# A change to a kernel

A Trainium2 kernel in raw Bass. Each change is traced through the code before it is run; then its result is given, and at the end why.

## The inputs

From the reference program:

~~~python
D_MODEL = 1024
BATCH = 1
SEQ = 512
DEPTH = 2
DEC_BATCH = 8
DEC_SEQ = 8
PAST_LEN = 2048
PAGE_SIZE = 128
N_MIXERS = 2
N_ATTN_LAYERS = (DEPTH + 1) // 2
N_GLA_LAYERS = DEPTH // 2
EPS = 1e-6
WINDOW = 128
HEAD_DIM = 64
N_HEADS = D_MODEL // HEAD_DIM
N_KV_HEADS = 4
GROUP = N_HEADS // N_KV_HEADS
Q_DIM = N_HEADS * HEAD_DIM
KV_DIM = N_KV_HEADS * HEAD_DIM
GLA_HEADS = 4
GLA_DK = D_MODEL // 2
GLA_DV = D_MODEL
GLA_DK_HEAD = GLA_DK // GLA_HEADS
GLA_DV_HEAD = GLA_DV // GLA_HEADS
GLA_GATE_RANK = 16
GLA_GATE_NORMALIZER = 16.0
GLA_CHUNK = 64
GLA_IN_DIM = 2 * GLA_DK + 2 * GLA_DV + GLA_GATE_RANK
D_FF = -(-(8 * D_MODEL) // (3 * 256)) * 256
kernel_name = 'swa_gla_hybrid_decode_step'
_drawn_inputs = setup_inputs
def setup_inputs(seed: int = 0) -> dict:
    key = jax.random.key(seed)
    ks = jax.random.split(key, 18)
    f32 = jnp.float32
    nrm = lambda k, shape, scale: jax.random.normal(k, shape, f32) * scale
    return {
        'x_prompt': nrm(ks[0], (BATCH, SEQ, D_MODEL), 1.0),
        'x_sample': nrm(ks[1], (DEC_BATCH, DEC_SEQ, D_MODEL), 1.0),
        'cache_k': nrm(ks[2], (N_ATTN_LAYERS, DEC_BATCH, WINDOW, N_KV_HEADS, HEAD_DIM), 1.0),
        'cache_v': nrm(ks[3], (N_ATTN_LAYERS, DEC_BATCH, WINDOW, N_KV_HEADS, HEAD_DIM), 1.0),
        'state_gla': nrm(ks[4], (N_GLA_LAYERS, DEC_BATCH, GLA_HEADS, GLA_DK_HEAD, GLA_DV_HEAD), 1.0),
        'norm_mix': 1.0 + nrm(ks[5], (DEPTH, D_MODEL), 0.05),
        'norm_ffn': 1.0 + nrm(ks[6], (DEPTH, D_MODEL), 0.05),
        'norm_final': 1.0 + nrm(ks[7], (D_MODEL,), 0.05),
        'w_attn_in': nrm(ks[8], (N_ATTN_LAYERS, D_MODEL, Q_DIM + 2 * KV_DIM), D_MODEL ** -0.5),
        'w_attn_out': nrm(ks[9], (N_ATTN_LAYERS, Q_DIM, D_MODEL), Q_DIM ** -0.5),
        'attn_sinks': nrm(ks[10], (N_ATTN_LAYERS, N_HEADS), 0.5),
        'w_gla_in': nrm(ks[11], (N_GLA_LAYERS, D_MODEL, GLA_IN_DIM), D_MODEL ** -0.5),
        'w_gla_gate_up': nrm(ks[12], (N_GLA_LAYERS, GLA_GATE_RANK, GLA_DK), GLA_GATE_RANK ** -0.5),
        'b_gla_gate': nrm(ks[13], (N_GLA_LAYERS, GLA_DK), 0.1),
        'gla_out_norm': 1.0 + nrm(ks[14], (N_GLA_LAYERS, GLA_DV_HEAD), 0.05),
        'w_gla_out': nrm(ks[15], (N_GLA_LAYERS, GLA_DV, D_MODEL), GLA_DV ** -0.5),
        'w_ffn_in': nrm(ks[16], (DEPTH, D_MODEL, 2 * D_FF), D_MODEL ** -0.5),
        'w_ffn_out': nrm(ks[17], (DEPTH, D_FF, D_MODEL), D_FF ** -0.5),
    }
def setup_inputs(seed=0):
    import zlib
    import numpy as np
    out = dict(_drawn_inputs(seed))
    spreads = {}
    factors = {}
    for name, (base, spread) in spreads.items():
        noise = np.random.default_rng([zlib.crc32(name.encode()), seed]).standard_normal(out[name].shape)
        drawn = base * np.exp(spread * noise) if base else spread * noise
        out[name] = __import__('jax').numpy.asarray(drawn.astype(out[name].dtype))
    for name, factor in factors.items():
        out[name] = (out[name] * factor).astype(out[name].dtype)
    return out
~~~

## The kernel

This version passes the check below. Parts that the changes do not touch are left out, as marked.

~~~python
from contextlib import ExitStack
import numpy as np
import concourse.bass as bass
from concourse import mybir
F32 = mybir.dt.float32
FR = mybir.dt.float32r
BF16 = mybir.dt.bfloat16
U8 = mybir.dt.uint8
WIDTH = {F32: 4, FR: 4, BF16: 2, U8: 1}
ALU = mybir.AluOpType
ACT = mybir.ActivationFunctionType
P = 128
# ... lines 13 to 15 left out
NB, NT = 8, 8
NS_TOK = NB * NT
N = NP_TOK + NS_TOK
H = N // 2
NQB = NP_TOK // P
TT = NQB + 1
WIN = 128
HD = 64
NKV, GRP = 4, 4
CTX = WIN + NT
# ... lines 26 to 47 left out
        self.sem = sem
# ... lines 49 to 57 left out
class Chain:
    def __init__(self, eng, sem):
        self.eng, self.sem, self.n = eng, sem, 0
    def link(self, ins):
        self.n += 1
        ins.then_inc(self.sem, 1)
        self.eng.wait_ge(self.sem, self.n)
# ... lines 65 to 99 left out
def build(nc, io):
    with ExitStack() as es:
        def sem(name):
            return es.enter_context(nc.semaphore(name))
        arena = es.enter_context(nc.sbuf_tensor("arena", [P, 212800], U8))
        here = [16512]
        def at(name, off, shape, dt=F32):
# ... lines 107 to 123 left out
        ident = sb("ident", [P, P])
# ... lines 125 to 135 left out
        rd = sb("rd", [P, 2, 2])
        bm = sb("bm", [P, 4, NB])
# ... lines 138 to 140 left out
        km1 = sb("km1", [NS_TOK, NB])
# ... lines 142 to 153 left out
        QT = at("QT", r1, [P, 8, N])
        KT = at("KT", r1 + 18432, [P, 2, N])
        V = at("V", r1 + 23040, [P, TT, 256])
        OS = at("OS", r1 + 28160, [P, 2, 256])
        pn = at("pn", r1 + 30208, [P, 2, NB, NT])
        bias = at("bias", r2, [P, 16, 256])
        sbias = at("sbias", r2 + 16384, [P, 2, CTX])
        ktx = at("ktx", r2 + 17472, [P, 2, NB, CTX])
        PTs = at("PTs", r2 + 26176, [P, 2, 4, P])
        Vc = at("Vc", tail, [P, NB, 256])
        SC = at("SC", tail + 8192, [P, 2, 2, 260])
# ... lines 165 to 176 left out
        S = at("S", r2 + 11776, [P, NCH, DV])
        qm = at("qm", r2 + 19968, [P, NB, NB, NT])
        km = at("km", r2 + 22016, [NS_TOK, NB, P])
        og = at("og", r2 + 26112, [P, TT, DV])
        rz = at("rz", tail, [P, N])
        S0 = at("S0", tail + 2304, [P, NB, DV])
        cm = at("cm", tail + 10496, [P, 4 * P], U8)
        cms = at("cms", tail + 11008, [NS_TOK, NS_TOK], U8)
        eye8 = at("eye8", tail + 11072, [P, NB, NB])
        scanm = at("scanm", tail + 11328, [P, N], BF16)
        QS = sq
        gd = sq
        junk = acc
        ps = es.enter_context(nc.psum_tensor("ps", [P, 8, 512], F32))
        s_x = [sem(f"x_loaded{c}") for c in range(KC)]
        s_gain = sem("gains_loaded")
        s_const = sem("constants_loaded")
        s_attc = sem("attention_tables_loaded")
        s_glac = sem("gla_tables_loaded")
        s_out = sem("outputs_stored")
        arrived = [sem(f"weights_arrived{i}") for i in range(STAGE)]
        zeroed = sem("zero_written")
        hi_split = sem("weights_hi_split")
        act_split = sem("weights_hi_split_by_scalar")
        w_split = sem("weights_split")
        w_used = sem("blocks_done")
        x_new, sq_done, hi_done = sem("x_updated"), sem("squares_done"), sem("x_hi_done")
        acc_done, lo_done = sem("squares_added"), sem("x_lo_done")
        norm_mm, std_done, rbc_done = sem("norm_summed"), sem("rms_done"), sem("inv_rms_done")
        tile_read = Tally(sem("tile_read"), tiles_in_order())
        g_read, u_read = [sem("g_read0"), sem("g_read1")], [sem("u_read0"), sem("u_read1")]
        silu_done = [sem("silu_done0"), sem("silu_done1")]
        h_hi, h_lo = [sem("h_hi0"), sem("h_hi1")], [sem("h_lo0"), sem("h_lo1")]
        d_mul = [sem("down_scaled0"), sem("down_scaled1")]
# ... lines 211 to 219 stand in the diff
        gp = Tally(sem("gla_tensor"), gla_tensor_events())
        gv = Tally(sem("gla_vector"), gla_vector_events())
        ga = Tally(sem("gla_scalar"), gla_scalar_events())
        v_read = Tally(sem("v_tiles_read"), [(part, t) for part in range(3) for t in range(TT)])
        block = es.enter_context(nc.Block())
        def pair(b):
            return ps[:, b:b + 2, 0:H]
        def cols(t, c):
            return t[:, c, :].rearrange("p (a n) -> p a n", a=2)
        def halves(t):
            return t[:, :].rearrange("p (a n) -> p a n", a=2)
        @block.sync
        def _(sp):
            w = io["w_blocks"]
            sp.dma_start(wst[:, 0, :], w[0]).then_inc(arrived[0], 16)
            for n in range(1, STAGE):
                if n == 2:
                    for c in range(2, KC):
                        sp.dma_start(x[:, c, :], io["x"][:, c, :]).then_inc(s_x[c], 16)
                sp.dma_start(wst[:, n, :], w[n]).then_inc(arrived[n], 16)
                if n == 2:
                    consts = (("epsc", epsc), ("mean1", mean1), ("ident", ident), ("sinkp", sinkp), ("sinks", sinks),
                              ("bm", bm), ("bgate", bgate), ("gnorm", gnorm), ("wup", wup), ("km1", km1))
# ... lines 243 to 290 left out
        def _(pe):
            mm = nc.tensor.matmul
            def three(out, stat, mov, start, stop):
                mm(out, stat[0], mov[0], start=start, stop=False)
                mm(out, stat[0], mov[1], start=False, stop=False)
                return mm(out, stat[1], mov[0], start=False, stop=stop)
            def feature_block(b, slot, src, c0, nch, first, last, fresh=None, part=None):
                lo, hi = part or (0, nch)
                for c in range(lo, hi):
# ... lines 300 to 302 left out
                    for a in range(2):
                        s = slice(a * H, (a + 1) * H)
                        ins = three(ps[:, b + a, 0:H], (whi[:, slot, w], wlo[:, slot, w]),
                                    (src[0][:, c0 + c, s], src[1][:, c0 + c, s]),
# ... lines 307 to 314 left out
            def norm_sums(k, b, columns):
# ... lines 316 to 318 left out
                for a in range(2):
                    ins = mm(ps[:, b + a, 0:H], mean1[:, :], acc[:, a * H:(a + 1) * H], start=True, stop=True)
                if columns:
                    for t in range(TT):
                        m = min(P, N - t * P)
                        ins = mm(ps[0:m, 2, 2 * t:2 * t + 2], acc[:, t * P:t * P + m], mean1[:, 0:2],
# ... lines 325 to 334 left out
                            pe.wait_ge(lo_done, KC * fresh + k + 1)
                        if k == norm_before:
                            norm_sums(fresh, 0, True)
                        w = slice(c * width, (c + 1) * width)
                        for t in range(TT):
                            m = min(P, N - t * P)
                            tok = slice(t * P, t * P + m)
                            ins = three(ps[0:m, 3 + t, 0:width], (xhi[:, k, tok], xlo[:, k, tok]),
                                        (whi[:, n % RING, w], wlo[:, n % RING, w]), k == 0, k == KC - 1)
                    ins.then_inc(w_used, 1)
            v_blocks(B_V0, 2, 256, fresh=0, norm_before=KC - 1)
            pe.wait_ge(std_done, 1)
            tile(B_K, 0, xs)
            pe.wait_ge(v_read.sem, v_read[0, 0])
            tile(B_K + 1, 2, xs)
            tile(B_Q, 0, xs, before=("K", 0))
            pe.wait_ge(v_read.sem, v_read[0, TT - 1])
# ... lines 352 to 359 stand in the diff
                    k0 = (i - 1) * P if i else 0
# ... lines 361 to 367 stand in the diff
                    if s == 32:
                        pe.wait_ge(tile_read.sem, tile_read["Q", 7])
                        pe.wait_ge(s_ktx, 3)
                    q = slice(HD * e, HD * e + HD)
                    for b2 in range(2):
                        b = 2 * pb + b2
# ... lines 374 to 427 stand in the diff
                if n + 1 < 8:
                    blk = B_Q + n + 1
                    if i == 0:
                        pe.wait_ge(w_split, blk + 1)
                        pe.wait_ge(tile_read.sem, tile_read["Q", n])
                    ins = feature_block(0, blk % RING, xs, 0, KC, True, True, part=(2 * i, 2 * i + 2))
                    if i == NQB - 1:
                        ins.then_inc(w_used, 1)
                if s < 40:
                    scores(s)
                if 1 <= s < 41:
# ... lines 439 to 445 stand in the diff
                if m >= 2:
                    pe.wait_ge(x_new, m - 1)
                tile(B_O0 + m, 2 * (m % 2), hs)
            def ffn(l):
                k = 2 * l + 1
                pe.wait_ge(w_split, B_F1[l] + 1)
                pe.wait_ge(x_new, KC * k - 1)
                feature_block(0, B_F1[l] % RING, xs, 0, KC, True, True, fresh=k).then_inc(w_used, 1)
                norm_sums(k, 4, False)
                pe.wait_ge(w_split, B_F1[l] + 2)
                pe.wait_ge(x_new, KC * k)
                feature_block(2, (B_F1[l] + 1) % RING, xs, 0, KC, True, True).then_inc(w_used, 1)
                with pe.Fori(1, FC) as f:
                    for u in range(2):
                        pe.wait_ge(w_split, f * 2 + (B_F1[l] + u + 1))
                        pe.wait_ge([g_read, u_read][u][l], f)
                        feature_block(2 * u, (B_F1[l] + u) % RING, xs, 0, KC, True, True).then_inc(w_used, 1)
# ... lines 463 to 490 left out
            def gate_pre(h):
# ... lines 492 to 494 left out
                    pe.wait_ge(gv.sem, gv["on", h - 2] if h > 1 else gv["z", 0])
                for a in range(2):
                    ins = mm(ps[:, 4 + a, 0:H], wup[:, h, :], gd[0:RANK, a * H:(a + 1) * H], start=True, stop=True)
                ins.then_inc(gp.sem, gp.one("z", h))
            def scores_and_keys(h):
# ... lines 500 to 504 left out
                for t in range(NQB):
                    ts = slice(t * P, (t + 1) * P)
                    ins = mm(ps[:, 6, ts], k1[:, ts], q1[:, ts], start=True, stop=True)
                ins.then_inc(gp.sem, gp.one("at", h))
                mm(ps[0:NS_TOK, 7, 0:NS_TOK], k1[:, NP_TOK:N], q1[:, NP_TOK:N], start=True,
                   stop=True).then_inc(gp.sem, gp.one("ats", h))
                for t in range(NQB):
                    ts = slice(t * P, (t + 1) * P)
                    ins = mm(ps[:, 4, ts], k2[:, ts], ident[:, :], start=True, stop=True, is_transpose=True)
                ins.then_inc(gp.sem, gp.one("ke", h))
                mm(ps[0:NS_TOK, 5, 0:P], k2[:, NP_TOK:N], ident[:, :], start=True, stop=True,
                   is_transpose=True).then_inc(gp.sem, gp.one("kes", h))
            def state_updates(h):
                pe.wait_ge(ga.sem, ga["ke", h])
                pe.wait_ge(gv.sem, gv["ats", h])
                for u, (b, c) in enumerate(((6, 0), (7, 1), (4, 4), (5, 5))):
                    for i in range(2):
                        r = slice(CH * (c % 2), CH * (c % 2) + CH)
                        ins = mm(ps[:, b, i * DV:(i + 1) * DV], ke[r, (c + 2 * i) // 2, :],
                                 VG[r, (c + 2 * i) // 2, h * DV:(h + 1) * DV], start=True, stop=True)
                    ins.then_inc(gp.sem, gp.one(f"u{u}", h))
            def outputs(h):
                pe.wait_ge(gv.sem, gv["sb", h])
                for o in range(2):
                    for i in range(2):
                        t = 2 * o + i
                        out = slice(i * DV, (i + 1) * DV)
                        mm(ps[:, 6 + o, out], AT[:, t, :], VG[:, t, h * DV:(h + 1) * DV], start=True,
                           stop=False, skip_group_check=True)
                        for c in (2 * t, 2 * t + 1):
                            if c:
                                r = slice(CH * (c % 2), CH * (c % 2) + CH)
                                ins = mm(ps[r, 6 + o, out], q2[:, c * CH:(c + 1) * CH], S[:, c - 1, :],
# ... lines 538 to 541 left out
                mm(ps[0:NS_TOK, 4, 0:DV], AT[0:NS_TOK, NQB, 0:NS_TOK],
                   VG[0:NS_TOK, NQB, h * DV:(h + 1) * DV], start=True, stop=False)
                for b in range(NB):
                    ins = mm(ps[0:NS_TOK, 4, 0:DV], qm[:, b, :, :], S0[:, b, :], start=False,
                             stop=(b == NB - 1))
                ins.then_inc(gp.sem, gp.one("os", h))
            def sequence_updates(h):
                pe.wait_ge(gv.sem, gv["km", h])
                for i, b in enumerate((5, 6, 7, 4)):
                    if i == 1:
                        pe.wait_ge(ga.sem, ga["og", h])
                    for e in range(2):
                        ins = mm(ps[:, b, e * DV:(e + 1) * DV], km[:, 2 * i + e, :],
                                 VG[0:NS_TOK, NQB, h * DV:(h + 1) * DV], start=True, stop=True)
                    ins.then_inc(gp.sem, gp.one(f"v{i}", h))
            def turn_outputs(h):
                pe.wait_ge(gv.sem, gv["on", h])
                for d in range(2):
                    for t in range(NQB):
                        ins = mm(ps[:, 6 + d, t * P:(t + 1) * P], og[:, t, d * P:(d + 1) * P], ident[:, :],
                                 start=True, stop=True, is_transpose=True)
                    ins.then_inc(gp.sem, gp.one(f"y{d}", h))
                for d in range(2):
                    ins = mm(ps[:, 5, YS + d * NS_TOK:YS + (d + 1) * NS_TOK], og[0:NS_TOK, NQB, d * P:(d + 1) * P],
                             ident[0:NS_TOK, 0:NS_TOK], start=True, stop=True, is_transpose=True)
# ... lines 567 to 571 left out
            def project_out(m, c0, c1):
                if c0 == 0:
# ... lines 574 to 576 left out
                ins = feature_block(2 * m, (B_O1 + m) % RING, hs, 0, KC, True, True, part=(c0, c1))
# ... lines 578 to 612 left out
        def _(dve):
            chain = Chain(dve, v_chain)
            tt, ts, stt = nc.vector.tensor_tensor, nc.vector.tensor_scalar, nc.vector.scalar_tensor_tensor
# ... lines 616 to 621 left out
            def prepare(k, m, first=False):
                if k < 4:
                    dve.wait_ge(hi_done, m + (KC * k + 1))
                    stt(chunk(xlo, m), chunk(x, m), gain(k, m), raw(chunk(xhi, m)), ALU.mult,
# ... lines 626 to 631 left out
                else:
                    dve.wait_ge(acc_done, m + KC * k)
                    tt(acc[:, :], acc[:, :], sq[:, :], ALU.add).then_inc(acc_done, 1)
            def inv_rms(k, columns):
                dve.wait_ge(std_done, k + 1)
                ins = nc.vector.reciprocal(rbc[:, :], std[:, :])
                if columns:
                    nc.vector.reciprocal(rcol[:, 0:NQB], scol[:, 0:NQB])
                    ins = nc.vector.reciprocal(rcol[0:NS_TOK, NQB:TT], scol[0:NS_TOK, NQB:TT])
                ins.then_inc(rbc_done, 1)
                dve.wait_ge(rbc_done, k + 1)
            def read_values(part, last_block, dst, c0, width):
                dve.wait_ge(w_used, last_block + 1)
                for t in range(TT):
                    m = min(P, N - t * P)
                    ts(dst[0:m, t, c0:c0 + width], ps[0:m, 3 + t, 0:width], rcol[0:m, t:t + 1], None,
                       ALU.mult).then_inc(v_read.sem, v_read.one(part, t))
            def read_tile(key, n, b, dst, scale=None):
                dve.wait_ge(w_used, n + 1)
                ins = (tt(dst, pair(b), halves(rbc), ALU.mult) if scale is None else
                       stt(dst, pair(b), scale, halves(rbc), ALU.mult, ALU.mult))
                ins.then_inc(tile_read.sem, tile_read.one(*key))
            dve.wait_ge(arrived[0], 16)
            chain.link(nc.vector.tensor_copy(whi[:, 0, :], wst[:, 0, :]))
            tt(wlo[:, 0, :], wst[:, 0, :], raw(whi[:, 0, :]), ALU.subtract).then_inc(w_split, 1)
# ... lines 657 to 660 left out
            dve.wait_ge(s_const, 16 * N_CONST)
            inv_rms(0, True)
            read_values(0, B_V0 + 1, V, 0, 256)
            for t in range(2):
                read_tile(("K", t), B_K + t, 2 * t, cols(KT, t))
            dve.wait_ge(s_attc, 16 * N_ATTC)
            dve.wait_ge(tile_read.sem, tile_read["K", 1])
            nc.vector.tensor_copy(ktx[:, :, :, WIN:CTX],
                                  KT[:, :, NP_TOK:N].rearrange("p t (b k) -> p t b k", b=NB)).then_inc(s_ktx, 1)
            read_tile(("Q", 0), B_Q, 0, cols(QT, 0), HD ** -0.5)
            def biased(s):
                par = s % 2
                if s >= 2:
                    dve.wait_ge(pt_done, s - 1)
                if s < 32:
                    n, i = divmod(s, NQB)
                    c0 = 0 if i else P
                    nc.vector.tensor_copy(SC[:, par, :, 256:257], sinkp[:, n, :].unsqueeze(2))
# ... lines 679 to 685 stand in the diff
                else:
                    e = s % 2
# ... lines 688 to 710 stand in the diff
                src = ps[q, s % 2, t * P:(t + 1) * P].rearrange("p (b g j k) -> p g b j k", b=2, g=2, j=GRP)[:, t]
                tok = slice(NP_TOK + 2 * NT * pb, NP_TOK + 2 * NT * (pb + 1))
                return src, [o[q, GRP * t:GRP * (t + 1), tok].rearrange("p j (b k) -> p b j k", b=2)
                             for o in (hhi, hlo)]
            for s in range(43):
                n, i = divmod(s, NQB)
                if n + 1 < 8 and i == NQB - 1:
                    read_tile(("Q", n + 1), B_Q + n + 1, 0, cols(QT, n + 1), HD ** -0.5)
                    if (n + 1) % GRP == GRP - 1:
                        t = (n + 1) // GRP
                        dve.wait_ge(tile_read.sem, tile_read["Q", n + 1])
                        for b in range(NB):
                            tok = slice(NP_TOK + b * NT, NP_TOK + (b + 1) * NT)
                            c = 32 * (NB * t + b)
# ... lines 725 to 742 stand in the diff
                        src, (hi, lo) = sample_views(s - 3, t)
                        ins = tt(lo, src, raw(hi), ALU.subtract)
                    ins.then_inc(o_lo, 1)
            def add_projection(b0, k, m):
                dve.wait_ge(w_used, b0 + m + 1)
                tt(cols(x, m), pair(2 * (m % 2)), cols(x, m), ALU.add).then_inc(x_new, 1)
                prepare(k, m, m == 0)
            for m in range(KC):
                add_projection(B_O0, 1, m)
            def ffn(l):
                k = 2 * l + 1
                inv_rms(k, False)
                def hidden(f, first):
                    dve.wait_ge(w_used, f * 2 + (B_F1[l] + 1))
                    if not first:
                        dve.wait_ge(silu_done[l], f)
                    tt(halves(gs), pair(0), halves(rbc), ALU.mult).then_inc(g_read[l], 1)
                    dve.wait_ge(w_used, f * 2 + (B_F1[l] + 2))
                    dve.wait_ge(silu_done[l], f + 1)
                    tt(halves(h32), pair(2), halves(sg), ALU.mult).then_inc(u_read[l], 1)
                    dve.wait_ge(h_hi[l], f + 1)
                    tt(chunk(hlo, f), h32[:, :], raw(chunk(hhi, f)), ALU.subtract).then_inc(h_lo[l], 1)
# ... lines 765 to 767 left out
                def down(m, odd, first):
                    dve.wait_ge(w_used, m * 3 + (B_F2[l] + 3))
                    tt(halves(gs), pair(2 * odd), halves(rbc), ALU.mult).then_inc(d_mul[l], 1)
                    dve.wait_ge(d_mul[l], m + 1)
                    tt(chunk(x, m), gs[:, :], chunk(x, m), ALU.add).then_inc(x_new, 1)
# ... lines 773 to 779 left out
            chain.link(nc.vector.memset(AT[:, :, :], 0.0))
# ... lines 781 to 783 left out
            tt(gd[0:RANK, :].rearrange("p (a n) -> p a n", a=2), ps[0:RANK, 0:2, 0:H],
               rbc[0:RANK, :].rearrange("p (a n) -> p a n", a=2),
               ALU.mult).then_inc(tile_read.sem, tile_read.one("gate", 0))
# ... lines 787 to 789 left out
            nc.vector.tensor_copy(cms[:, :], k1[0:NS_TOK, 0:NS_TOK])
            chain.link(nc.vector.tensor_copy(scanm[:, :], q2[:, :]))
            def prompt_view(t):
                return t[:, 0:NP_TOK].rearrange("p (c k) -> p c k", k=CH)
            def sample_view(t):
                return t[:, NP_TOK:N].rearrange("p (c k) -> p c k", k=NT)
            def sig(ins, key, h):
                ins.then_inc(gv.sem, gv.one(key, h))
            def gates(h):
# ... lines 799 to 801 left out
                ts(halves(t1), pair(4), bgate[:, h:h + 1], None, ALU.add).then_inc(gv.sem, gv.one("z", h))
            def decay(h):
# ... lines 804 to 806 left out
                nc.vector.tensor_tensor_scan(bb[:, h % 2, :], scanm[:, :], t1[:, :], 0.0, ALU.mult,
                                             ALU.add).then_inc(gv.sem, gv.one("scan", h))
            def decayed(h):
                b = bb[:, h % 2, :]
                dve.wait_ge(gv.sem, gv["scan", h])
                for view, k in ((prompt_view, CH), (sample_view, NT)):
                    ins = tt(view(t1), view(b), view(b)[:, :, k // 2:k // 2 + 1].to_broadcast([P, 8, k]), ALU.subtract)
                ins.then_inc(gv.sem, gv.one("d1", h))
                for view, k in ((prompt_view, CH), (sample_view, NT)):
                    ins = tt(view(t2), view(b)[:, :, k - 1:k].to_broadcast([P, 8, k]), view(b), ALU.subtract)
# ... lines 817 to 819 left out
                tt(q1[:, :], q1[:, :], QK[:, 2 * h, :], ALU.mult).then_inc(gv.sem, gv.one("q1", h))
                dve.wait_ge(ga.sem, ga["e2", h])
                tt(k1[:, :], k1[:, :], QK[:, 2 * h + 1, :], ALU.mult).then_inc(gv.sem, gv.one("k1", h))
                dve.wait_ge(ga.sem, ga["ek", h])
                tt(k2[:, :], k2[:, :], QK[:, 2 * h + 1, :], ALU.mult).then_inc(gv.sem, gv.one("k2", h))
            def carried(h):
                dve.wait_ge(ga.sem, ga["e3", h])
                tt(q2[:, :], q2[:, :], QK[:, 2 * h, :], ALU.mult).then_inc(gv.sem, gv.one("q2", h))
# ... lines 828 to 843 left out
            def turned_outputs(h):
                dve.wait_ge(silr_done, 2 * h + 2)
                dve.wait_ge(gp.sem, gp["ys", h])
                for d, y in enumerate((t1, t2)):
                    stt(y[:, 0:NP_TOK], ps[:, 6 + d, :], gnorm[:, d:d + 1], silr[:, 2 * h + d, 0:NP_TOK],
                        ALU.mult, ALU.mult)
                    ins = stt(y[:, NP_TOK:N], ps[:, 5, YS + d * NS_TOK:YS + (d + 1) * NS_TOK], gnorm[:, d:d + 1],
                              silr[:, 2 * h + d, NP_TOK:N], ALU.mult, ALU.mult)
                sig(ins, "yt", h)
                dve.wait_ge(ga.sem, ga["hi", h])
                for d, y in enumerate((t1, t2)):
                    ins = tt(hlo[:, 2 * h + d, :], y[:, :], raw(hhi[:, 2 * h + d, :]), ALU.subtract)
                sig(ins, "lo", h)
            def masked_scores(h):
                if h:
                    dve.wait_ge(gp.sem, gp["os", h - 1])
                dve.wait_ge(gp.sem, gp["at", h])
# ... lines 861 to 863 left out
                sig(nc.vector.copy_predicated(AT[0:NS_TOK, NQB, 0:NS_TOK], cms[:, :],
                                              ps[0:NS_TOK, 7, 0:NS_TOK]), "ats", h)
            def by_sequence(h):
                dve.wait_ge(gv.sem, gv["q2", h])
                sig(tt(qm[:, :, :, :], sample_view(q2).unsqueeze(1).to_broadcast([P, NB, NB, NT]),
                       eye8[:, :, :].unsqueeze(3).to_broadcast([P, NB, NB, NT]), ALU.mult), "qm", h)
# ... lines 870 to 872 left out
                sig(tt(km[:, :, :], ke[0:NS_TOK, NQB, :].unsqueeze(1).to_broadcast([NS_TOK, NB, P]),
                       km1[:, :].unsqueeze(2).to_broadcast([NS_TOK, NB, P]), ALU.mult), "km", h)
            def states(h):
                if h:
                    dve.wait_ge(s_sp, 16 * h)
                for c in range(NCH):
# ... lines 879 to 884 left out
                    else:
                        ins = stt(S[:, c, :], S[:, c - 1, :], dcol[:, h % 2, c:c + 1], u, ALU.mult, ALU.add)
# ... lines 887 to 891 left out
                    else:
                        chain.link(ins)
            def sequence_states(h):
                dve.wait_ge(gp.sem, gp["v3", h])
                for b in range(NB):
                    ins = stt(S0[:, b, :], S0[:, b, :], dcol[:, h % 2, 8 + b:9 + b],
                              ps[:, (5, 6, 7, 4)[b // 2], (b % 2) * DV:(b % 2 + 1) * DV], ALU.mult, ALU.add)
                sig(ins, "v", h)
            def normed(h):
                dve.wait_ge(ga.sem, ga["rt", h])
                nc.vector.reciprocal(ss[:, 1, 0:NQB], ss[:, 1, 0:NQB])
                sig(nc.vector.reciprocal(ss[0:NS_TOK, 1, NQB:TT], ss[0:NS_TOK, 1, NQB:TT]), "rs", h)
                dve.wait_ge(gv.sem, gv["rs", h])
                for t in range(TT):
                    m = P if t < NQB else NS_TOK
                    ins = ts(og[0:m, t, :], og[0:m, t, :], ss[0:m, 1, t:t + 1], None, ALU.mult)
# ... lines 908 to 940 left out
            for m in range(KC):
                stt(x[:, m, :], x[:, m, :], gains[:, 4, m:m + 1], rbc[:, :], ALU.mult, ALU.mult).then_inc(y_done, 1)
        @block.scalar
        def _(act):
            chain = Chain(act, a_chain)
            fn = nc.scalar.activation
# ... lines 947 to 950 left out
            def prepare(k, m, first=False):
                if k:
                    act.wait_ge(x_new, m + (KC * (k - 1) + 1))
                if k < 4:
                    fn(chunk(xhi, m), chunk(x, m), ACT.Copy, scale=gain(k, m)).then_inc(hi_done, 1)
                if k or not first:
                    act.wait_ge(acc_done, m + KC * k)
                fn(sq[:, :] if isinstance(m, int) else sq[:, :].unsqueeze(1), chunk(x, m),
                   ACT.Square).then_inc(sq_done, 1)
            def rms(k, b, columns):
                act.wait_ge(norm_mm, k + 1)
                ins = fn(halves(std), pair(b), ACT.Sqrt, bias=epsc[:, :])
                if columns:
                    fn(scol[:, 0:NQB], ps[:, 2, 0:2 * NQB].rearrange("p (t e) -> p t e", e=2)[:, :, 0], ACT.Sqrt,
                       bias=epsc[:, :])
                    ins = fn(scol[0:NS_TOK, NQB:TT], ps[0:NS_TOK, 2, 2 * NQB:2 * NQB + 1], ACT.Sqrt,
                             bias=epsc[0:NS_TOK, :])
# ... lines 968 to 977 left out
            for dst, name in ((ktx[:, :, :, 0:WIN], "ktx"), (bias[:, :, :], "bias"), (sbias[:, :, :], "sbias"),
                              (Vc[:, :, :], "vc")):
                act.dma_start(dst, io[name]).then_inc(s_attc, 16)
            act.dma_start(io["k_kept"], io["k_cache"][:, NT:WIN, :]).then_inc(s_out, 16)
            act.dma_start(io["v_kept"], io["v_cache"][:, NT:WIN, :]).then_inc(s_out, 16)
            act.wait_ge(tile_read.sem, tile_read["K", 1])
            act.dma_start(io["k_new"], KT[:, :, NP_TOK - WIN:N]).then_inc(s_out, 16)
            act.dma_start(io["v_new"][0:P, :], V[:, NQB - 1, :]).then_inc(s_out, 16)
            act.dma_start(io["v_new"][P:P + NS_TOK, :], V[0:NS_TOK, NQB, :]).then_inc(s_out, 16)
            def exps(s):
                par = s % 2
                act.wait_ge(sm_done, s + 1)
                if s < 32:
                    c0 = 0 if s % NQB else P
                    for hd in range(2):
                        ins = fn(SC[:, par, hd, c0:257], SC[:, par, hd, c0:257], ACT.Exp, bias=nm[:, par, hd:hd + 1],
                                 accum_out=dn[:, par, hd:hd + 1])
                else:
                    ins = fn(SC[:, par, 0, 0:CTX + 1], SC[:, par, 0, 0:CTX + 1], ACT.Exp, bias=nm[:, par, 0:1],
                             accum_out=dn[:, par, 0:1])
                ins.then_inc(ex_done, 1)
            def turned(s):
                par = s % 2
                act.wait_ge(pt_done, s + 1)
# ... lines 1002 to 1025 stand in the diff
                        src = ps[q, e, t * P:(t + 1) * P].rearrange("p (b g j k) -> p g b j k", b=2, g=2, j=GRP)[:, t]
                        tok = slice(NP_TOK + 2 * NT * pb, NP_TOK + 2 * NT * (pb + 1))
                        ins = fn(hhi[q, GRP * t:GRP * (t + 1), tok].rearrange("p j (b k) -> p b j k", b=2), src,
                                 ACT.Copy)
                    ins.then_inc(o_hi, 1)
            for m in range(KC):
                prepare(1, m, m == 0)
            def ffn(l):
                k = 2 * l + 1
                rms(k, 4, False)
                def hidden(f, first):
                    act.wait_ge(g_read[l], f + 1)
                    if not first:
                        act.wait_ge(u_read[l], f)
                    fn(sg[:, :], gs[:, :], ACT.Silu).then_inc(silu_done[l], 1)
                    act.wait_ge(u_read[l], f + 1)
                    fn(chunk(hhi, f), h32[:, :] if isinstance(f, int) else h32[:, :].unsqueeze(1),
                       ACT.Copy).then_inc(h_hi[l], 1)
                n0 = B_F1[l] + 2
                def split(j, r=0):
# ... lines 1046 to 1048 left out
                    fn(whi[:, n % RING, :], wst[:, n % STAGE, :], ACT.Copy).then_inc(act_split, 1)
# ... lines 1050 to 1065 left out
            for dst, name in ((q1[:, 0:NQB * P], "cm"), (k1[0:NS_TOK, 0:NS_TOK], "cms"), (q2[:, :], "scanm"),
# ... lines 1067 to 1070 left out
            def log_term(h):
                act.wait_ge(gv.sem, gv["z", h])
                fn(t2[:, :], t1[:, :], ACT.Abs).then_inc(ga.sem, ga.one("abs", h))
                act.wait_ge(ga.sem, ga["abs", h])
                fn(t2[:, :], t2[:, :], ACT.Exp, scale=-1.0).then_inc(ga.sem, ga.one("exp", h))
                act.wait_ge(ga.sem, ga["exp", h])
                fn(t2[:, :], t2[:, :], ACT.Ln, bias=1.0).then_inc(ga.sem, ga.one("ln", h))
            def decays(h):
# ... lines 1079 to 1082 left out
                fn(q1[:, :], t1[:, :], ACT.Exp, scale=g).then_inc(ga.sem, ga.one("e1", h))
                fn(k1[:, :], t1[:, :], ACT.Exp, scale=-g).then_inc(ga.sem, ga.one("e2", h))
                act.wait_ge(gv.sem, gv["d2", h])
                fn(k2[:, :], t2[:, :], ACT.Exp, scale=g).then_inc(ga.sem, ga.one("ek", h))
                fn(dcol[:, h % 2, 0:8], b[:, CH - 1:NP_TOK:CH], ACT.Exp, scale=g)
                fn(dcol[:, h % 2, 8:16], b[:, NP_TOK + NT - 1:N:NT], ACT.Exp, scale=g
                   ).then_inc(ga.sem, ga.one("dec", h))
            def decay_in(h):
# ... lines 1091 to 1093 left out
                fn(q2[:, :], bb[:, h % 2, :], ACT.Exp, scale=1.0 / 16.0).then_inc(ga.sem, ga.one("e3", h))
# ... lines 1095 to 1097 left out
            def output_hi(h):
                act.wait_ge(gv.sem, gv["yt", h])
                for d, y in enumerate((t1, t2)):
                    ins = fn(hhi[:, 2 * h + d, :], y[:, :], ACT.Copy)
                ins.then_inc(ga.sem, ga.one("hi", h))
            def turned_keys(h):
# ... lines 1104 to 1106 left out
                fn(ke[:, 0:NQB, :], ps[:, 4, :].rearrange("p (t k) -> p t k", k=P), ACT.Copy)
                act.wait_ge(gp.sem, gp["kes", h])
                fn(ke[0:NS_TOK, NQB, :], ps[0:NS_TOK, 5, 0:P], ACT.Copy).then_inc(ga.sem, ga.one("ke", h))
            def outputs(h):
                for o in range(2):
                    act.wait_ge(gp.sem, gp[f"o{o}", h])
                    fn(og[:, 2 * o:2 * o + 2, :], ps[:, 6 + o, :].rearrange("p (t k) -> p t k", k=DV), ACT.Copy)
                act.wait_ge(gp.sem, gp["os", h])
                fn(og[0:NS_TOK, NQB, :], ps[0:NS_TOK, 4, 0:DV], ACT.Copy).then_inc(ga.sem, ga.one("og", h))
                act.wait_ge(ga.sem, ga["og", h])
                for t in range(TT):
                    m = P if t < NQB else NS_TOK
                    ins = fn(junk[0:m, 0:DV], og[0:m, t, :], ACT.Square, accum_out=ss[0:m, 0, t:t + 1])
                    if t < TT - 1:
                        chain.link(ins)
                ins.then_inc(ga.sem, ga.one("sq", h))
                act.wait_ge(ga.sem, ga["sq", h])
                fn(ss[:, 1, 0:NQB], ss[:, 0, 0:NQB], ACT.Sqrt, scale=1.0 / DV, bias=epsc[:, :])
                fn(ss[0:NS_TOK, 1, NQB:TT], ss[0:NS_TOK, 0, NQB:TT], ACT.Sqrt, scale=1.0 / DV,
                   bias=epsc[0:NS_TOK, :]).then_inc(ga.sem, ga.one("rt", h))
            for h in range(GH):
                ahead = head_blocks(h)
                nxt = h + 1 < GH
                for j in range(4):
                    if j < len(ahead) and ahead[j][0] == "r":
                        act.wait_ge(tile_read.sem, tile_read[ahead[j]])
                        fn(silr[:, ahead[j][1], :], rz[:, :], ACT.Silu).then_inc(silr_done, 1)
# ... lines 1134 to 1163 left out
def tables():
# ... lines 1165 to 1168 left out
    t["ident"] = np.eye(P, dtype=f)
    dist = np.arange(P)[:, None] + WIN - np.arange(2 * WIN)[None]
    ok = (dist >= 0) & (dist <= WIN)
    heads = [8 * (n // 4) + 4 * hd + n % 4 for n in range(8) for hd in range(2)]
    t["bias"] = np.stack([np.where(ok, -SLOPES[h] * dist.astype(f), f(NEG)).astype(f) for h in heads], 1)
    rows = np.arange(P)
    gg, j, tok = rows // 32 % 2, rows // 8 % 4, rows % 8
    dist = tok[:, None] + WIN - np.arange(CTX)[None]
    ok = (dist >= 0) & (dist <= WIN)
    t["sbias"] = np.stack([np.where(ok, -SLOPES[4 * (2 * gg + e) + j][:, None] * dist.astype(f), f(NEG)).astype(f)
                           for e in range(2)], 1)
    t["bm"] = np.stack([(2 * pb + rows // 64)[:, None] == np.arange(NB)[None] for pb in range(4)], 1).astype(f)
    t["km1"] = (np.arange(NS_TOK)[:, None] // NT == np.arange(NB)[None]).astype(f)
    s, q = np.arange(P)[:, None], np.arange(P)[None]
    t["cm"] = np.tile(((s // CH == q // CH) & (s <= q)).astype(f), (1, 4))
    s, q = np.arange(NS_TOK)[:, None], np.arange(NS_TOK)[None]
    t["cms"] = ((s // NT == q // NT) & (s <= q)).astype(f)
    t["eye8"] = np.broadcast_to(np.eye(NB, dtype=f), (P, NB, NB)).copy()
    n = np.arange(N)
    starts = np.where(n < NP_TOK, n % CH == 0, (n - NP_TOK) % NT == 0)
# ... lines 1189 to 1193 left out
def weight_blocks(w_attn_in, w_attn_out, w_gla_in, w_gla_out, w_ffn_in, w_ffn_out):
# ... lines 1195 to 1210 left out
    add(tiles_of(wi[:, :1024].reshape(D, 2, 2, 4, HD).transpose(0, 1, 3, 2, 4).reshape(D, D)))
    add(tiles_of(wo.reshape(2, 2, 4, HD, D).transpose(0, 2, 1, 3, 4).reshape(D, D)))
# ... lines 1213 to 1227 left out
def kernel(x_prompt, x_sample, cache_k, cache_v, state_gla, norm_mix, norm_ffn, norm_final,
# ... lines 1229 to 1237 left out
    feed["x"] = by_feature(np.concatenate([x_prompt[0], x_sample.reshape(NS_TOK, D)], 0))
# ... lines 1239 to 1247 left out
    feed["k_cache"] = cache_k[0].reshape(NB, WIN, 256)
    feed["v_cache"] = cache_v[0].reshape(NB, WIN, 256)
    feed["ktx"] = cache_k[0].reshape(NB, WIN, 2, P).transpose(3, 2, 0, 1)
    feed["vc"] = cache_v[0].reshape(NB, WIN, 256).transpose(1, 0, 2)
# ... lines 1252 to 1256 left out
    outs = {"y": (P, KC, N), "k_new": (P, 2, WIN + NS_TOK), "v_new": (WIN + NS_TOK, 256),
            "k_kept": (NB, WIN - NT, 256), "v_kept": (NB, WIN - NT, 256),
            "s_prompt": (GH, DK, DV), "s_sample": (GH, DK, NB, DV)}
# ... lines 1260 to 1265 left out
    k_new = got["k_new"].transpose(2, 1, 0).reshape(WIN + NS_TOK, 256)
    heads = lambda a: np.ascontiguousarray(a).reshape(a.shape[:-1] + (NKV, HD))[None]
    def window(kept, new):
        return heads(np.concatenate([kept, new[WIN:].reshape(NB, NT, 256)], 1))
    return (np.ascontiguousarray(y[:NP_TOK])[None], np.ascontiguousarray(y[NP_TOK:]).reshape(NB, NT, D),
            heads(k_new[:WIN][None]), heads(got["v_new"][:WIN][None]),
# ... lines 1272 to 1274 left out
~~~

## The check

Each version is built for the chip and then run in the instruction-level simulator with its race detector on. The run must end, and the outputs must be finite and agree with the reference within bounds. A version can fail by a data race, a semaphore race, a deadlock, NaN or inf, wrong values, a read of memory that it has not written, or a refusal by the build. The simulator fills memory that was never written with NaN and refuses most reads of bytes that still belong to an earlier tile.

## Change 1, to the kernel above

~~~diff
--- before.py
+++ after.py
@@ -211,9 +211,9 @@
         y_done, s_y = sem("y_done"), sem("y_stored")
         v_chain, a_chain = sem("vector_chain"), sem("scalar_chain")
         s_ktx = sem("new_keys_placed")
-        sc_done, sm_done, ex_done, pr_done = sem("scores_done"), sem("scores_biased"), sem("exp_done"), sem("probs_done")
-        pt_done, pt_read, pv_done = sem("probs_turned"), sem("probs_turned_copied"), sem("pv_done")
-        os_done, ot_done = sem("sample_o_copied"), sem("sample_o_turned")
+        sc_done, sm_done, ex_done, pn_done = sem("scores_done"), sem("scores_biased"), sem("exp_done"), sem("new_keys_part_done")
+        pt_done, pt_read, pv_done = sem("exp_turned"), sem("exp_turned_copied"), sem("pv_done")
+        os_done, ot_done = sem("attn_o_scaled"), sem("attn_o_turned")
         o_hi, o_lo = sem("attn_o_hi"), sem("attn_o_lo")
         silr_done = sem("silu_r_done")
         s_s0in, s_s0out, s_sp = sem("sample_states_loaded"), sem("sample_states_stored"), sem("prompt_state_stored")
@@ -352,8 +352,8 @@
             pe.wait_ge(tile_read.sem, tile_read["K", 1])
             def scores(s):
                 par = s % 2
-                if s >= 2:
-                    pe.wait_ge(sm_done, s - 1)
+                if s:
+                    pe.wait_ge(sm_done, s)
                 if s < 32:
                     n, i = divmod(s, NQB)
                     pe.wait_ge(tile_read.sem, tile_read["Q", n])
@@ -361,7 +361,7 @@
                     c0 = 0 if i else P
                     for hd in range(2):
                         q = slice(HD * hd, HD * hd + HD)
-                        ins = mm(ps[:, 3 + 2 * par + hd, c0:256], QT[q, n, i * P:(i + 1) * P],
+                        ins = mm(ps[:, 3 + hd, c0:256], QT[q, n, i * P:(i + 1) * P],
                                  KT[q, n // GRP, k0:(i + 1) * P], start=True, stop=True)
                 else:
                     pb, e = divmod(s - 32, 2)
@@ -374,54 +374,60 @@
                         for gg in range(2):
                             r = 32 * (2 * b2 + gg)
                             c = 32 * (NB * gg + b)
-                            ins = mm(ps[r:r + 32, 3 + 2 * par, 0:CTX], QS[q, c:c + 32],
+                            ins = mm(ps[r:r + 32, 3 + par, 0:CTX], QS[q, c:c + 32],
                                      ktx[q, gg, b, :], start=True, stop=True)
                 ins.then_inc(sc_done, 1)
             def turn(s):
                 par = s % 2
-                pe.wait_ge(pr_done, s + 1)
-                if s >= 1:
-                    pe.wait_ge(pt_read, s)
+                if s >= 2:
+                    pe.wait_ge(pt_read, s - 1)
                 if s < 32:
+                    pe.wait_ge(ex_done, s + 1)
                     for hd in range(2):
                         for kc in range(0 if s % NQB else 1, 2):
-                            ins = mm(ps[:, 7, (2 * hd + kc) * P:(2 * hd + kc + 1) * P],
+                            ins = mm(ps[:, 5 + par, (2 * hd + kc) * P:(2 * hd + kc + 1) * P],
                                      SC[:, par, hd, kc * P:(kc + 1) * P], ident[:, :], start=True, stop=True,
                                      is_transpose=True)
                 else:
-                    mm(ps[:, 7, 0:P], SC[:, par, 0, 0:P], ident[:, :], start=True, stop=True, is_transpose=True)
-                    ins = mm(ps[0:NS_TOK, 7, P:2 * P], pn[:, par, :, :], ident[:, :],
+                    pe.wait_ge(pn_done, s - 31)
+                    mm(ps[:, 5 + par, 0:P], SC[:, par, 0, 0:P], ident[:, :], start=True, stop=True, is_transpose=True)
+                    ins = mm(ps[0:NS_TOK, 5 + par, P:2 * P], pn[:, par, :, :], ident[:, :],
                              start=True, stop=True, is_transpose=True)
                 ins.then_inc(pt_done, 1)
             def values(s):
                 par = s % 2
                 pe.wait_ge(pt_read, s + 1)
+                if s:
+                    pe.wait_ge(os_done, s)
                 if s < 32:
                     n, i = divmod(s, NQB)
-                    if i == 0 and n >= 1:
-                        pe.wait_ge(o_lo, n)
                     for hd in range(2):
                         g = 2 * (n // GRP) + hd
                         for kc in range(0 if i else 1, 2):
-                            ins = mm(ps[HD * hd:HD * hd + HD, 2, i * P:(i + 1) * P],
-                                     V[:, i - 1 + kc, g * HD:(g + 1) * HD], PTs[:, par, 2 * hd + kc, :],
-                                     start=(kc == 0 or i == 0), stop=(kc == 1))
+                            ins = mm(ps[:, 7, HD * hd:HD * (hd + 1)], PTs[:, par, 2 * hd + kc, :],
+                                     V[:, i - 1 + kc, g * HD:(g + 1) * HD], start=(kc == 0 or i == 0), stop=(kc == 1))
                 else:
-                    pe.wait_ge(o_lo, 8) if s == 32 else pe.wait_ge(os_done, s - 32)
                     pb = (s - 32) // 2
                     for b2 in range(2):
-                        mm(ps[64 * b2:64 * b2 + 64, 2, 0:256], PTs[:, par, 0, 64 * b2:64 * b2 + 64],
+                        mm(ps[64 * b2:64 * b2 + 64, 7, 0:256], PTs[:, par, 0, 64 * b2:64 * b2 + 64],
                            Vc[:, 2 * pb + b2, :], start=True, stop=False)
-                    ins = mm(ps[:, 2, 0:256], PTs[0:NS_TOK, par, 1, :], V[0:NS_TOK, NQB, :], start=False, stop=True)
+                    ins = mm(ps[:, 7, 0:256], PTs[0:NS_TOK, par, 1, :], V[0:NS_TOK, NQB, :], start=False, stop=True)
                 ins.then_inc(pv_done, 1)
             def turn_out(s):
                 par = s % 2
-                pe.wait_ge(os_done, s - 31)
-                if s >= 34:
-                    pe.wait_ge(o_lo, 8 + s - 33)
-                for t in range(2):
-                    ins = mm(ps[:, par, t * P:(t + 1) * P], OS[:, par, t * P:(t + 1) * P], ident[:, :],
-                             start=True, stop=True, is_transpose=True)
+                pe.wait_ge(os_done, s + 1)
+                if s < 32:
+                    n, i = divmod(s, NQB)
+                    if i == 0 and n:
+                        pe.wait_ge(o_lo, n)
+                    ins = mm(ps[:, 2, i * P:(i + 1) * P], OS[:, par, 0:P], ident[:, :], start=True, stop=True,
+                             is_transpose=True)
+                else:
+                    if s >= 34:
+                        pe.wait_ge(o_lo, 8 + s - 33)
+                    for t in range(2):
+                        ins = mm(ps[:, par, t * P:(t + 1) * P], OS[:, par, t * P:(t + 1) * P], ident[:, :],
+                                 start=True, stop=True, is_transpose=True)
                 ins.then_inc(ot_done, 1)
             for s in range(43):
                 n, i = divmod(s, NQB)
@@ -439,7 +445,7 @@
                     turn(s - 1)
                 if 2 <= s < 42:
                     values(s - 2)
-                if s >= 35:
+                if s >= 3:
                     turn_out(s - 3)
             pe.wait_ge(o_lo, 16)
             for m in range(KC):
@@ -679,7 +685,7 @@
                     dve.wait_ge(sc_done, s + 1)
                     for hd in range(2):
                         ins = nc.vector.tensor_tensor_reduce(
-                            SC[:, par, hd, c0:256], ps[:, 3 + 2 * par + hd, c0:256], bias[:, 2 * n + hd, c0:256],
+                            SC[:, par, hd, c0:256], ps[:, 3 + hd, c0:256], bias[:, 2 * n + hd, c0:256],
                             1.0, sinkp[:, n, hd:hd + 1], ALU.add, ALU.max, mx[:, par, hd:hd + 1])
                     chain.link(ins)
                     ts(nm[:, par, :], mx[:, par, :], -1.0, None, ALU.mult).then_inc(sm_done, 1)
@@ -688,23 +694,31 @@
                     nc.vector.tensor_copy(SC[:, par, 0, CTX:CTX + 1], sinks[:, e:e + 1])
                     dve.wait_ge(sc_done, s + 1)
                     chain.link(nc.vector.tensor_tensor_reduce(
-                        SC[:, par, 0, 0:CTX], ps[:, 3 + 2 * par, 0:CTX], sbias[:, e, :],
+                        SC[:, par, 0, 0:CTX], ps[:, 3 + par, 0:CTX], sbias[:, e, :],
                         1.0, sinks[:, e:e + 1], ALU.add, ALU.max, mx[:, par, 0:1]))
                     ts(nm[:, par, 0:1], mx[:, par, 0:1], -1.0, None, ALU.mult).then_inc(sm_done, 1)
-            def probs(s):
+            def inverse_sums(s):
                 par = s % 2
+                if s >= 2:
+                    dve.wait_ge(os_done, s - 1)
                 dve.wait_ge(ex_done, s + 1)
                 if s < 32:
-                    c0 = 0 if s % NQB else P
                     chain.link(nc.vector.reciprocal(rd[:, par, :], dn[:, par, :]))
-                    for hd in range(2):
-                        ins = ts(SC[:, par, hd, c0:256], SC[:, par, hd, c0:256], rd[:, par, hd:hd + 1], None, ALU.mult)
-                    ins.then_inc(pr_done, 1)
                 else:
+                    tt(pn[:, par, :, :], SC[:, par, 0, WIN:CTX].unsqueeze(1).to_broadcast([P, NB, NT]),
+                       bm[:, (s - 32) // 2, :].unsqueeze(2).to_broadcast([P, NB, NT]), ALU.mult).then_inc(pn_done, 1)
                     chain.link(nc.vector.reciprocal(rd[:, par, 0:1], dn[:, par, 0:1]))
-                    chain.link(ts(SC[:, par, 0, 0:CTX], SC[:, par, 0, 0:CTX], rd[:, par, 0:1], None, ALU.mult))
-                    tt(pn[:, par, :, :], SC[:, par, 0, WIN:CTX].unsqueeze(1).to_broadcast([P, NB, NT]),
-                       bm[:, (s - 32) // 2, :].unsqueeze(2).to_broadcast([P, NB, NT]), ALU.mult).then_inc(pr_done, 1)
+            def scaled(s):
+                par = s % 2
+                dve.wait_ge(pv_done, s + 1)
+                if s >= 2:
+                    dve.wait_ge(ot_done, s - 1)
+                if s < 32:
+                    tt(OS[:, par, 0:P].rearrange("p (h d) -> p h d", h=2),
+                       ps[:, 7, 0:P].rearrange("p (h d) -> p h d", h=2),
+                       rd[:, par, :].unsqueeze(2).to_broadcast([P, 2, HD]), ALU.mult).then_inc(os_done, 1)
+                else:
+                    ts(OS[:, par, :], ps[:, 7, 0:256], rd[:, par, 0:1], None, ALU.mult).then_inc(os_done, 1)
             def sample_views(s, t):
                 e, pb = s % 2, (s - 32) // 2
                 q = slice(HD * e, HD * e + HD)
@@ -725,18 +739,16 @@
                             ins = nc.vector.tensor_copy(QS[:, c:c + 32].rearrange("p (j k) -> p j k", j=GRP),
                                                         QT[:, GRP * t:GRP * (t + 1), tok])
                         ins.then_inc(s_ktx, 1)
+                if 1 <= s < 41:
+                    inverse_sums(s - 1)
                 if s < 40:
                     biased(s)
-                    probs(s)
-                if s >= 5 and (s - 5) % NQB == 0 and (s - 5) // NQB < 8:
-                    n = (s - 5) // NQB
+                if 2 <= s < 42:
+                    scaled(s - 2)
+                if s >= 6 and s % NQB == 2 and s < 38:
+                    n = (s - 6) // NQB
                     dve.wait_ge(o_hi, n + 1)
                     tt(hlo[:, n, 0:NP_TOK], ps[:, 2, :], raw(hhi[:, n, 0:NP_TOK]), ALU.subtract).then_inc(o_lo, 1)
-                if s >= 34 and s < 42:
-                    dve.wait_ge(pv_done, s - 1)
-                    if s >= 36:
-                        dve.wait_ge(ot_done, s - 35)
-                    nc.vector.tensor_copy(OS[:, s % 2, :], ps[:, 2, 0:256]).then_inc(os_done, 1)
                 if s >= 35:
                     dve.wait_ge(o_hi, 8 + s - 34)
                     for t in range(2):
@@ -1002,24 +1014,24 @@
                 if s >= 2:
                     act.wait_ge(pv_done, s - 1)
                 if s < 32 and s % NQB:
-                    ins = fn(PTs[:, par, :, :], ps[:, 7, :].rearrange("p (u k) -> p u k", k=P), ACT.Copy)
+                    ins = fn(PTs[:, par, :, :], ps[:, 5 + par, :].rearrange("p (u k) -> p u k", k=P), ACT.Copy)
                 elif s < 32:
-                    ins = fn(PTs[:, par, 1::2, :], ps[:, 7, :].rearrange("p (u k) -> p u k", k=P)[:, 1::2, :], ACT.Copy)
+                    ins = fn(PTs[:, par, 1::2, :], ps[:, 5 + par, :].rearrange("p (u k) -> p u k", k=P)[:, 1::2, :], ACT.Copy)
                 else:
-                    fn(PTs[:, par, 0, :], ps[:, 7, 0:P], ACT.Copy)
-                    ins = fn(PTs[0:NS_TOK, par, 1, :], ps[0:NS_TOK, 7, P:2 * P], ACT.Copy)
+                    fn(PTs[:, par, 0, :], ps[:, 5 + par, 0:P], ACT.Copy)
+                    ins = fn(PTs[0:NS_TOK, par, 1, :], ps[0:NS_TOK, 5 + par, P:2 * P], ACT.Copy)
                 ins.then_inc(pt_read, 1)
             for s in range(43):
+                if 1 <= s < 41:
+                    turned(s - 1)
                 if s < 40:
                     exps(s)
-                if 1 <= s < 41:
-                    turned(s - 1)
-                if s >= 5 and (s - 5) % NQB == 0 and (s - 5) // NQB < 8:
-                    n = (s - 5) // NQB
-                    act.wait_ge(pv_done, NQB * (n + 1))
+                if s >= 6 and s % NQB == 2 and s < 38:
+                    n = (s - 6) // NQB
+                    act.wait_ge(ot_done, NQB * (n + 1))
                     fn(hhi[:, n, 0:NP_TOK], ps[:, 2, :], ACT.Copy).then_inc(o_hi, 1)
                 if s >= 35:
-                    act.wait_ge(ot_done, s - 34)
+                    act.wait_ge(ot_done, s - 2)
                     for t in range(2):
                         e, pb = (s - 3) % 2, (s - 35) // 2
                         q = slice(HD * e, HD * e + HD)
~~~

### Trace

1. Hunks, in order.
   - Semaphores: `pr_done` is replaced by `pn_done`; others only change label.
   - `scores`: waits `sm_done >= s` from s=1. Prompt uses banks 3+hd, samples 3+par.
   - `turn`: banks 5+par. It waits on `ex_done` (prompt) or `pn_done` (sample), and on `pt_read >= s-1`.
   - `values`: bank 7, operands swapped for the prompt, new wait `os_done >= s`.
   - `turn_out`: now for all s. Prompt goes to bank 2, samples to banks 0/1.
   - PE loop: `turn_out(s-3)` from s=3.
   - DVE `biased`: new banks. `probs` becomes `inverse_sums` plus `scaled`, which writes `OS`.
   - DVE loop: `inverse_sums(s-1)`, `biased(s)`, `scaled(s-2)`; prompt lo part at s=6,10,...,34.
   - ACT: `turned(s-1)` before `exps(s)`; prompt hi part waits `ot_done`; the sample wait becomes `s-2`.

2. Score banks 3 and 4. Does `scores(s)` overwrite scores still being read? `pe.wait_ge(sm_done, s)` needs s increments. Number s comes from the `ts(nm...)` of `biased(s-1)`, behind the chained reduce that reads bank 4, with the bank 3 reduce ahead of it in DVE's FIFO. At s=1 the wait is 1, at s=32 it is 32, at s=39 it is 39. From s=32, `ps[r:r+32, 3 + par, 0:CTX]` and the read `ps[:, 3 + par, 0:CTX]` name the same bank. Before s=0 the V tiles in banks 3..7 are covered by `v_read[0, TT - 1]` and the K tile in banks 2,3 by `tile_read["K", 1]`. Closed.

3. Turn banks 5 and 6. `turn(s)` waits `pt_read >= s-1`, which is `turned(s-2)`, the previous reader of bank 5+par. s=2 waits 1, s=39 waits 38. ACT reads 5+par after `pt_done >= s+1`. For s%4==0 only slots 1 and 3 are written, and `1::2` copies only those. The source: prompt waits `ex_done >= s+1`, incremented by the second head's Exp behind the first in ACT's FIFO; with c0=P, kc=1 reads columns 128..255, inside c0:257. Sample s=32 waits `pn_done >= 1`, s=39 waits 8. Does that also cover the `SC` columns 0:128 written by ACT? `inverse_sums` passes `dve.wait_ge(ex_done, s + 1)` before the pn instruction whose completion increments, so it does.

4. Reuse of `SC`, `mx`, `nm`, `dn`. `biased(s)` waits `pt_done >= s-1`, so `turn(s-2)` has read `SC[:, par]`. In sample steps DVE also reads `SC` for `pn`, but `turn(s-2)` waited on that instruction's increment. `nm[:, par]` was read by `exps(s-2)`; `inverse_sums(s-1)`, just ahead, waits `ex_done >= s`. `exps(s)` rewrites `dn[:, par]`; its last reader, the reciprocal of `inverse_sums(s-2)`, is chained before `biased(s)`, whose `sm_done` ACT awaits. Closed.

5. `rd` and `pn`. `inverse_sums(s)` writes `rd[:, par]` while `scaled(s-2)` may be the last reader: `dve.wait_ge(os_done, s - 1)` is exactly that completion (s=2 waits 1, s=39 waits 38). `pn[:, par]` was last read by `turn(s-2)`; `os_done` s-1 follows `pv_done >= s-1`, follows `pt_read >= s-1`, follows `pt_done >= s-1`. The new `rd` is chained before `scaled(s)` uses it an iteration later, so the Trainium skill's warning about a stale [P,1] operand (VectorE page) is met by the link.

6. Bank 7. `values(s)` waits `os_done >= s`, so `scaled(s-1)` has finished reading. `scaled(s)` waits `pv_done >= s+1`. Does the second head's start erase the first? As the Trainium skill puts it (PSUM page), `first_mm` clears bits over the bank and quadrants, not data. For i=1..3: head 0 runs kc=0 start, kc=1 stop, and only then head 1 starts, on columns 64:128. Head 0's sum is complete and its data remains. For i=0 the only matmul has start and stop True. In sample steps the two starts cover rows 0..63 and 64..127, different quadrants, then the full-height matmul adds on set bits. No loss.

7. Orientation. `PTs[:, par, u, :]` has keys on partitions and queries on the free axis. As stationary with `V` [key, 64] moving, the result is [query, 64] at columns 64*hd. `scaled` multiplies by `rd[:, par, :]` broadcast over 64, one inverse per query and head, matching the [P, 2, HD] view. The sums include the sink because `exps` runs to 257 (or CTX+1). Transposing `OS[:, par, 0:P]` gives rows 64*hd+d by tokens in `ps[:, 2, i*P:...]`, the layout that the old matmul produced. In sample steps output rows are the query rows, so `rd[:, par, 0:1]` scales the right row, the unnormalised `pn` contribution included. Exponentials are at most about 1 after the maximum, so nothing overflows. The `tt` has one PSUM input, one SBUF input and an SBUF output, which is legal.

8. `OS`. It runs from r1+28160 for 2*256*4 = 2048 bytes to 30208, where `pn` starts; `V` ends at 23040+5120 = 28160. It is now written from s=2 rather than 34. Printed neighbours QT, KT and V do not reach it; the omitted allocations decide whether some other buffer overlaps, and nothing printed shows one. Reuse: `scaled(s)` waits `ot_done >= s-1`, the completion of `turn_out(s-2)`. `turn_out(s)` waits `os_done >= s+1`. Closed.

9. Bank 2. Tiles 4n..4n+3 fill it. ACT at s=6 waits `ot_done >= 4`, at s=34 waits 32. DVE waits `o_hi >= n+1`, then increments `o_lo`. `turn_out(4n)` waits `o_lo >= n`: s=4 waits 1, s=28 waits 7. The trip test s%4==2, 6<=s<38 gives 6,10,...,34: eight. Banks 0/1: `turn_out(32)` follows PE's wait on `Q` 7. ACT at s=35 waits `ot_done >= 33`, at 42 waits 40. `turn_out(34)` waits `o_lo >= 9`, `turn_out(39)` waits 14. The total is 16, as the final wait needs.

10. Is there a cycle? Middle iteration s=15.
    - PE: `scores(15)` needs DVE's `biased(14)`; `turn(14)` needs `exps(14)`; `values(13)` needs `turned(13)` (ACT 14) and `scaled(12)` (DVE 14); `turn_out(12)` needs `scaled(12)` and `o_lo >= 3`, from DVE iteration 14.
    - DVE 14: the lo part needs ACT's `ot_done >= 12`, from `turn_out(11)` at PE 14.
    - DVE 15: `read_tile` needs PE's feature block, ahead of `scores(15)`. `inverse_sums(14)` needs `exps(14)`; `biased(15)` needs `scores(15)`; `scaled(13)` needs `values(13)` and `turn_out(11)`.
    - ACT 15: `turned(14)` needs `turn(14)` and `values(12)`; `exps(15)` needs `biased(15)`.
    All dependencies point backwards.

11. Sample case and tail. PE's `turn(32)` in iteration 33 needs `inverse_sums(32)`, the first DVE step of iteration 33, which needs only `exps(32)` and earlier work. Would PE block DVE's `biased(33)`? `scores(33)` precedes `turn(32)`, so it does not. Iteration 34: `turn_out(31)` needs `o_lo >= 7` no later than at s=28, and ACT's wait of 32 is met by it. Tail: `inverse_sums(39)` at 40, `scaled(39)` at 41, `turn_out(39)` at 42. Counts for `pt_done`, `pv_done`, `os_done` and `ot_done` all reach 40.

12. `PTs` reuse: `turned(s)` still waits `pv_done >= s-1`. Each changed semaphore has one incrementing engine, in order. After the loop, `tile(B_O0 + m, ...)` uses banks 2,3 (then 0,1) after `o_lo` 16, past every read of those banks. `pr_done` has no user left in the printed lines.

13. No fault is found. The riskiest access is bank 7, now single-buffered between `values` and `scaled`; it is closed by `pe.wait_ge(os_done, s)` with `dve.wait_ge(pv_done, s + 1)`. What remains is the omitted allocations around the earlier use of `OS`. The forecast is that the version passes.

Verdict before the run: it passes the check (chance of passing: 93 in 100).

### Result

The version passed the check.

## Why change 1 passed

A near version failed with a data race:

~~~text
PsumBankConflict: PSUM bank conflict (core 0): PE WRITE(ps) and the earlier PE WRITE(ps) both use PSUM bank 3, partitions 0-31, and nothing orders them: the earlier instruction is PE instruction #284 and engine PE is only synchronized with PE instructions through #271. PSUM collision: two Tensor Engine matmuls from different row tiles (stationary operands at SBUF partitions 0 and 64, tiling mode 64x128) write the same PSUM bank quadrant (partitions 0-127 and 0-127) without ordering. The PE array runs different row tiles of one tiling mode concurrently; on trn2 this is NRT error 1004 (PSUM_COLLISION) at 4 or more fp32 columns per matmul and silently wrong sums at 1-2 columns.
[cut]
~~~

From that version to this one:

~~~diff
--- before.py
+++ after.py
@@ -353,6 +353,6 @@
             def scores(s):
                 par = s % 2
-                if s >= 2:
-                    pe.wait_ge(sm_done, s - 1)
+                if s:
+                    pe.wait_ge(sm_done, s)
                 if s < 32:
                     n, i = divmod(s, NQB)
@@ -362,5 +362,5 @@
                     for hd in range(2):
                         q = slice(HD * hd, HD * hd + HD)
-                        ins = mm(ps[:, 3 + par, 256 * hd + c0:256 * hd + 256], QT[q, n, i * P:(i + 1) * P],
+                        ins = mm(ps[:, 3 + hd, c0:256], QT[q, n, i * P:(i + 1) * P],
                                  KT[q, n // GRP, k0:(i + 1) * P], start=True, stop=True)
                 else:
@@ -686,5 +686,5 @@
                     for hd in range(2):
                         ins = nc.vector.tensor_tensor_reduce(
-                            SC[:, par, hd, c0:256], ps[:, 3 + par, 256 * hd + c0:256 * hd + 256], bias[:, 2 * n + hd, c0:256],
+                            SC[:, par, hd, c0:256], ps[:, 3 + hd, c0:256], bias[:, 2 * n + hd, c0:256],
                             1.0, sinkp[:, n, hd:hd + 1], ALU.add, ALU.max, mx[:, par, hd:hd + 1])
                     chain.link(ins)
@@ -700,4 +700,6 @@
             def inverse_sums(s):
                 par = s % 2
+                if s >= 2:
+                    dve.wait_ge(os_done, s - 1)
                 dve.wait_ge(ex_done, s + 1)
                 if s < 32:
~~~

The easiest place to break is `scores(s)`, where two heads use different PE row tiles. `q = slice(HD * hd, HD * hd + HD)` starts the stationary operand `QT[q, n, ...]` at partition 0 for head 0 and 64 for head 1, and nothing waits between those two matmuls. The line that keeps them safe is `ps[:, 3 + hd, c0:256]`: row tile 0 writes bank 3, row tile 64 writes bank 4.

The near version wrote `ps[:, 3 + par, 256 * hd + c0:256 * hd + 256]`. Both heads then shared one bank at disjoint columns, in the same quadrants. The message describes exactly this: bank 3, stationary partitions 0 and 64, tiling mode 64x128. That it is the two heads of one step is likely, since the message gives ids and not source lines. The rule is in the message and in the Trainium skill's PSUM page: two row tiles of one tiling mode may not write one bank quadrant concurrently.

With one bank per head, successive steps reuse banks 3 and 4, so `pe.wait_ge(sm_done, s)` must cover the previous step's reads, and it does. In sample steps `e` and `par` are both `s % 2`, so row tile 0 keeps bank 3 and row tile 64 keeps bank 4. The kernel before the change also separated the heads, with `3 + 2 * par + hd`. Behaviour on a chip was not run.

The trace in hindsight. The forecast was right. Step 2 came nearest: it showed that `pe.wait_ge(sm_done, s)` protects the reads of banks 3 and 4. No step asked whether the two heads' matmuls, at stationary partitions 0 and 64, could collide in one bank; the trace left open the risk that the near version met. Step 13 named bank 7 as riskiest instead.

Step 12 is false in "uses banks 2,3 (then 0,1)": `tile(B_O0 + m, 2 * (m % 2), hs)` takes banks 0,1 at m=0 and 2,3 at m=1. The conclusion after `o_lo` 16 is unaffected.

Steps 8 and 13 rested on left-out allocations around `OS`. The pass shows no fault there in the simulator.

To carry over. When attention scores for heads at different stationary start partitions are moved between PSUM banks, check that row tiles of one tiling mode never write the same bank quadrant without ordering, even at disjoint columns. Then check that the wait matches the new reuse distance of each bank.
